# A change to a kernel

A Trainium2 kernel in raw Bass. Each change is traced through the code before it is run; then its result is given, and at the end why.

## The inputs

From the reference program:

~~~python
D_MODEL = 1024
BATCH = 1
SEQ = 1024
DEPTH = 2
GRID_W = 64
HEAD_DIM = D_MODEL // 16
GROUP_W = 4 * HEAD_DIM
MIX_WIDTH = 4 * GROUP_W
N_HEADS_A = 4
N_KV_A = 2
GQA_GROUP = N_HEADS_A // N_KV_A
N_HEADS_B = 4
MLA_Q_RANK = 3 * HEAD_DIM
MLA_KV_RANK = 2 * HEAD_DIM
MLA_NOPE = HEAD_DIM
MLA_ROPE = HEAD_DIM // 2
MLA_V = HEAD_DIM
N_HEADS_C = 4
DIFF_QK = HEAD_DIM // 2
DIFF_V = HEAD_DIM
N_HEADS_D = 4
NA_ROWS_MAX = 8
NA_COLS = 16
D_FF = 4 * D_MODEL
Q_BLOCK = 128
ROPE_BASE = 10000.0
EPS = 1e-6
A_COLS = (N_HEADS_A + 2 * N_KV_A) * HEAD_DIM
B_COLS = MLA_Q_RANK + MLA_KV_RANK + MLA_ROPE
C_COLS = 3 * GROUP_W
D_COLS = 3 * GROUP_W
IN_COLS = A_COLS + B_COLS + C_COLS + D_COLS
SPLITS = (A_COLS, A_COLS + B_COLS, A_COLS + B_COLS + C_COLS)
kernel_name = 'hybrid_parallel_heads_encoder'
_drawn_inputs = setup_inputs
def setup_inputs(seed: int = 0) -> dict:
    key = jax.random.key(seed)
    ks = jax.random.split(key, 26)
    L = DEPTH
    def dense(k, fan_in, fan_out):
        return jax.random.normal(k, (L, fan_in, fan_out), jnp.float32) * fan_in ** -0.5
    def gain(k, dim):
        return 1.0 + 0.02 * jax.random.normal(k, (L, dim), jnp.float32)
    def small(k, shape, sc):
        return sc * jax.random.normal(k, shape, jnp.float32)
    return {
        'x': jax.random.normal(ks[0], (BATCH, SEQ, D_MODEL), jnp.float32),
        'norm_mix_pre': gain(ks[1], D_MODEL),
        'norm_mix_post': gain(ks[2], D_MODEL),
        'norm_mlp_pre': gain(ks[3], D_MODEL),
        'norm_mlp_post': gain(ks[4], D_MODEL),
        'w_in': dense(ks[5], D_MODEL, IN_COLS),
        'a_q_norm': gain(ks[6], HEAD_DIM),
        'a_k_norm': gain(ks[7], HEAD_DIM),
        'b_cq_norm': gain(ks[8], MLA_Q_RANK),
        'b_ckv_norm': gain(ks[9], MLA_KV_RANK),
        'b_w_uq': dense(ks[10], MLA_Q_RANK, N_HEADS_B * (MLA_NOPE + MLA_ROPE)),
        'b_w_ukv': dense(ks[11], MLA_KV_RANK, N_HEADS_B * (MLA_NOPE + MLA_V)),
        'c_lambda_q1': small(ks[12], (L, DIFF_QK), 0.1),
        'c_lambda_k1': small(ks[13], (L, DIFF_QK), 0.1),
        'c_lambda_q2': small(ks[14], (L, DIFF_QK), 0.1),
        'c_lambda_k2': small(ks[15], (L, DIFF_QK), 0.1),
        'd_rel_bias': small(ks[16], (L, N_HEADS_D, 2 * NA_ROWS_MAX - 1, 2 * NA_COLS - 1), 0.1),
        'g_out_a': gain(ks[17], GROUP_W),
        'g_out_b': gain(ks[18], GROUP_W),
        'g_out_c': gain(ks[19], DIFF_V),
        'g_out_d': gain(ks[20], GROUP_W),
        'w_out': dense(ks[21], MIX_WIDTH, D_MODEL),
        'w_up': dense(ks[22], D_MODEL, D_FF),
        'w_down': dense(ks[23], D_FF, D_MODEL),
    }
def setup_inputs(seed=0):
    import zlib
    import numpy as np
    out = dict(_drawn_inputs(seed))
    spreads = {}
    factors = {'norm_mix_post': 2.98,
     'norm_mlp_pre': 3.546,
     'norm_mlp_post': 3.646,
     'a_q_norm': 7.639,
     'a_k_norm': 7.103,
     'b_cq_norm': 8.0,
     'b_ckv_norm': 3.879,
     'c_lambda_q2': 3.657,
     'c_lambda_k2': 2.975,
     'g_out_a': 5.992,
     'g_out_b': 6.314,
     'g_out_c': 8.0,
     'g_out_d': 6.119}
    for name, (base, spread) in spreads.items():
        noise = np.random.default_rng([zlib.crc32(name.encode()), seed]).standard_normal(out[name].shape)
        drawn = base * np.exp(spread * noise) if base else spread * noise
        out[name] = __import__('jax').numpy.asarray(drawn.astype(out[name].dtype))
    for name, factor in factors.items():
        out[name] = (out[name] * factor).astype(out[name].dtype)
    return out
~~~

## The kernel

This version passes the check below. Parts that the changes do not touch are left out, as marked.

~~~python
from contextlib import ExitStack
import itertools
import math
import numpy as np
import concourse.bass as bass
from concourse import mybir
ALU = mybir.AluOpType
ACT = mybir.ActivationFunctionType
AX_X = mybir.AxisListType.X
F32 = mybir.dt.float32
F32R = mybir.dt.float32r
P = 128
SEQ, D, DEPTH = 1024, 1024, 2
NT = SEQ // P
KT = D // P
HALF = 512
HD = 64
GRID_W = 64
NHEAD = 4
B_Q, B_KV, B_ROPE = 3 * HD, 2 * HD, HD // 2
# ... lines 21 to 23 left out
D0 = C0 + 12 * HD
FF = 4 * D
NA_R, NA_C = 8, 16
REL_C = 2 * NA_C - 1
REL_R = 2 * NA_R - 1
# ... lines 29 to 31 left out
MIN_START = 3.0e38
REL_PAD = 256
REL_ROW = REL_N + 2 * REL_PAD
GRID_H = SEQ // GRID_W
STRIP = P // GRID_H
REL_SPAN = REL_ROW + REL_C * GRID_H
SLOPES = [2.0 ** (-8.0 * (h + 1) / NHEAD) for h in range(NHEAD)]
def shape_constants():
# ... lines 40 to 52 left out
    rows = m % P // STRIP
# ... lines 54 to 66 left out
    }
# ... lines 68 to 74 stand in the diff
        self.now, self.by_name = 0, {}
# ... lines 76 to 88 left out
    def take(self, name, shape, dt=F32):
        size = 4 * math.prod(shape[1:])
        for span in self.spans:
            if span[1] - span[0] >= size:
                at, span[0] = span[0], span[0] + -(-size // 32) * 32
                return self.nc.alloc_sbuf_tensor_at(name, shape, dt, offset=self.base + at)
        raise ValueError(f"no room for {name}")
def build(nc, a, out):
    with ExitStack() as ctx:
        S = Sems(ctx, nc)
# ... lines 99 to 112 left out
        h_hi = sb(ctx, "h_hi", [P, KT, SEQ], F32R)
        h_lo = sb(ctx, "h_lo", [P, KT, SEQ], F32R)
        SB_END = 224 * 1024 - 32
        BASE = -(-(SB_END - nc.sbuf_bytes_remaining) // 32) * 32
        TOP = (SB_END - BASE) / 1024
        def arena(*spans):
            return Arena(nc, BASE, *spans)
        rel_scratch = nc.dram_tensor("rel_scratch", (DEPTH, REL_ROW), F32).ap()
        rel_rows = nc.dram_tensor("rel_rows", (DEPTH, P, REL_SPAN), F32).ap()
        cd_qk = nc.dram_tensor("cd_qk", (8, 2, P, SEQ), F32R).ap()
        cd_v = nc.dram_tensor("cd_v", (NT, P, 2 * NHEAD, P), F32R).ap()
        c_mix = nc.dram_tensor("c_mix", (NHEAD, P, NT, HD), F32).ap()
        NPAIR = FF // (2 * P)
# ... lines 126 to 136 left out
        def columns(src):
            return src.rearrange("(k p) n -> p k n", p=P)
        def transposes(pe, dst, src_of, n=8):
# ... lines 140 to 156 left out
        A_FIRST = 6
# ... lines 158 to 163 left out
        def tokens(t):
            return slice(t % NT * P, (t % NT + 1) * P)
        def front_stage(w, vec, wa_h, wa_l, opening):
# ... lines 167 to 173 stand in the diff
                for j, m in enumerate((arena((48, 68)), arena((0, 20)))):
                    ops.append({"q_s": m.take(f"c_q_s{j}", [P, 2, SEQ], F32R), "k_s": m.take(f"c_k_s{j}", [P, 2, SEQ], F32R),
                                "v_s": m.take(f"c_v_s{j}", [P, NT, P], F32R)})
                slots = (arena((20, 28)), arena((28, 36)), arena((68, 76)))
                u_h = [m.take(f"w_h{j}", [P, KT, P], F32R) for j, m in enumerate(slots)]
                u_l = [m.take(f"w_l{j}", [P, KT, P], F32R) for j, m in enumerate(slots)]
                u_raw = arena((76, 80)).take("w_raw", [P, KT, P])
                distance = arena((36, 43.5)).take("distance", [P, 2 * SEQ - P])
                mix_c = arena((43.5, 47.5)).take("mix_c", [P, 2, NT, HD])
# ... lines 183 to 187 left out
                st = arena((132, 140))
                st_h = st.take("p_h", [P, SEQ], F32R)
                st_l = st.take("p_l", [P, SEQ], F32R)
# ... lines 191 to 203 left out
                wv_h = arena((104, 120)).take("w_row_h", [P, KT, HALF], F32R)
# ... lines 205 to 211 stand in the diff
                    x = [m.take(f"x_first{j}", [P, NT // 2, D]) for j, m in enumerate((arena((48, 64)), arena((120, 136))))]
                    junk = arena((64, 68)).take("junk_first", [P, D])
                    gain = arena((40, 44)).take("gain_first", [P, D])
                    hn = [arena(span).take(f"hn_first{j}", [P, D]) for j, span in enumerate(((44, 48), (88, 92)))]
# ... lines 216 to 222 left out
                def unit_out(u):
                    return pair_of_banks(u_ps, 2 * u) if u < 2 else pair_of_banks(t_ps, 0)
                def unit_scale(u):
                    return 1.0 if u % 2 else c_scale[:, u // 2:u // 2 + 1] if u < 4 else -HD ** -0.5
                def s_ps(r):
# ... lines 228 to 234 stand in the diff
                    return (slice(None), n // 2 % 2, slice(b * NT // 2, (b + 1) * NT // 2),
                            slice(n % 2 * P, (n % 2 + 1) * P))
# ... lines 237 to 247 stand in the diff
                    return a_raw[r // 3][:, r % 3, :]
                @block.sync
                def _(sp):
# ... lines 251 to 254 left out
                    def unit(u):
                        if u >= 1:
                            sp.wait_ge(S["w_lo"], u)
                        sp.dma_start(u_raw[:, :, :], columns(w[:, unit_col[u]:unit_col[u] + P])).then_inc(S["w_landed"], 16)
                    def spill_values(t):
                        sp.wait_ge(S["v_lo"], t + 1)
                        sp.dma_start(cd_v[t].bitcast(F32), vt[:, t % 2].bitcast(F32)).then_inc(S[f"v_spilled{t % 2}"], 16)
                    def spill_half(u, j):
                        for part, src in enumerate((st_h, st_l)):
                            sp.dma_start(cd_qk[u, part][:, half(j)].bitcast(F32), src[:, half(j)].bitcast(F32)) \
                                .then_inc(S[f"spilled{j}"], 16)
# ... lines 266 to 268 left out
                            spill_half(u, j)
# ... lines 270 to 293 stand in the diff
                    def load_x():
                        for t in range(NT):
                            sp.dma_start(x[t // 4][:, t % 4, :], strip(a["x"], t)).then_inc(S[f"x_landed{t}"], 16)
                            if t == 0:
# ... lines 298 to 329 left out
                    for t in range(NT):
# ... lines 331 to 333 left out
                        if t == 4:
                            unit(2)
                    if opening:
                        spread_biases()
# ... lines 338 to 373 stand in the diff
                    if not opening:
                        clear_last(pool)
# ... lines 376 to 397 left out
                    def unit_weight_low(u):
                        pool.wait_ge(S["w_hi"], u + 1)
                        nc.gpsimd.tensor_tensor(u_l[u % 3][:, :, :], u_raw[:, :, :], u_h[u % 3][:, :, :], ALU.subtract) \
                            .then_inc(S["w_lo"], 1)
# ... lines 402 to 407 left out
                    for n in range(N_ALL):
# ... lines 409 to 413 left out
                        nc.gpsimd.tensor_tensor(first[:, n % 3, :], first[:, n % 3, :], second[:, n % 2, :],
# ... lines 415 to 422 stand in the diff
                @block.tensor
                def _(pe):
                    def row_product(i, k):
                        for x_, wt in ((h_hi, wv_h), (h_hi, wv_l), (h_lo, wv_h)):
# ... lines 427 to 429 left out
                        if k == KT - 1:
                            last.then_inc(S["row_done"], 1)
# ... lines 432 to 462 left out
                    for u in range(LEAD):
                        pe.wait_ge(S["w_lo"], u + 1)
                        if u < 2:
                            pe.wait_ge(S["row_taken"], NT - 2 + 2 * u)
                        for k in range(KT):
                            last = part_products(unit_out(u), u_h[u % 3][:, k, :], u_l[u % 3][:, k, :], h_hi[:, k, :],
                                                 h_lo[:, k, :], k == 0, k == KT - 1)
                        last.then_inc(S["gemm_done"], 1)
                    def fill(i, lo, hi):
# ... lines 472 to 483 stand in the diff
                    def scores(n, r):
# ... lines 485 to 489 left out
                        if t == 0 and r == 0:
                            pe.wait_ge(S[f"head_landed{h % 2}"], 16 * 9 * (h // 2 + 1))
                        for at in (0, HALF):
                            last = nc.tensor.matmul(s_ps(r)[:, at:at + HALF], ops[h % 2]["q_s"][:, r, tokens(t)],
                                                    ops[h % 2]["k_s"][:, r, at:at + HALF], start=True, stop=True)
                        last.then_inc(S["scores_done"], 1)
                    def turn(n, b):
                        if b == 0:
                            pe.wait_ge(S["combined"], n + 1)
                        if n == 0:
                            pe.wait_ge(S["lo_done"], LEAD)
                        else:
                            pe.wait_ge(S["pt_lo"], 2 * n + b - 1)
                        transposes(pe, t_ps[:, b, :], lambda k: first[:, n % 3, (4 * b + k) * P:(4 * b + k + 1) * P], 4) \
                            .then_inc(S["ptr_done"], 1)
# ... lines 505 to 511 stand in the diff
# ... lines 512 to 514 left out
                        if part == 1:
                            last.then_inc(S["pv_done"], 1)
                    def finish(g):
                        pe.wait_ge(S["ot_done"], g + 1)
# ... lines 519 to 527 stand in the diff
                        if 0 <= n - TURN_LAG < N_ALL:
# ... lines 529 to 540 left out
                def _(act):
                    def row_high(r):
# ... lines 543 to 546 left out
                        nc.scalar.activation(wv_h[:, r, :], row_source(r), ACT.Copy).then_inc(S["row_hi"], 1)
                    def a_row_high(r):
# ... lines 549 to 555 stand in the diff
                        act.wait_ge(S["row_done"], t + 1)
                        if t >= 2:
                            act.wait_ge(S[f"v_spilled{t % 2}"], 16 * (t // 2))
# ... lines 559 to 561 left out
                    def unit_weight_high(u):
                        if u >= 3:
                            act.wait_ge(S["gemm_done"], min(u - 2, LEAD))
                        if u >= 3 + LEAD:
                            act.wait_ge(S["fill_done"], 2 * (u - 2 - LEAD))
                        act.wait_ge(S["w_landed"], 16 * (u + 1))
                        nc.scalar.activation(u_h[u % 3][:, :, :], u_raw[:, :, :], ACT.Copy).then_inc(S["w_hi"], 1)
                    def unit_high(u):
# ... lines 570 to 575 left out
                        else:
                            for j in range(2):
                                act.wait_ge(S[f"spilled{j}"], 32 * u)
                        nc.scalar.activation(st_h[:, :], unit_out(u), ACT.Copy, scale=unit_scale(u)).then_inc(S["hi_done"], 1)
                    def fill_high(i):
# ... lines 581 to 587 stand in the diff
                        nc.scalar.activation(junk[:, :], x[t // 4][:, t % 4, :], ACT.Square,
# ... lines 589 to 669 left out
                    for n in range(N_ALL + VALUE_LAG):
# ... lines 671 to 678 left out
                        if n + 1 < N_ALL:
                            exponential(n + 1, 1)
# ... lines 681 to 688 stand in the diff
                        if n == N_ALL + 1:
                            a_row_high(0)
                        if n == N_ALL + 2:
                            for r in range(1, A_FIRST):
                                a_row_high(r)
                @block.vector
                def _(dve):
# ... lines 696 to 700 left out
                    def value_low(t):
# ... lines 702 to 705 left out
                        dve.sem_inc(S["row_taken"], 1)
                    def low_part(dst, src, hi, u):
                        if u % 2:
                            return nc.vector.tensor_tensor(dst, src, hi, ALU.subtract)
                        return nc.vector.scalar_tensor_tensor(out=dst, in0=src, scalar=unit_scale(u), in1=hi,
                                                              op0=ALU.mult, op1=ALU.subtract)
                    def unit_low(u):
                        dve.wait_ge(S["hi_done"], u + 1)
# ... lines 714 to 720 stand in the diff
                        if t >= 2:
# ... lines 722 to 725 left out
                    def h_low(t):
                        dve.wait_ge(S["h_hi_done"], t + 1)
                        nc.vector.tensor_tensor(h_lo[:, :, tokens(t)], by_feature(x_turned(t)),
                                                h_hi[:, :, tokens(t)], ALU.subtract).then_inc(S["h_lo_done"], 1)
# ... lines 730 to 744 left out
                    def maximum(n, r):
# ... lines 746 to 748 left out
                        nc.vector.tensor_tensor_reduce(out=s_ps(r), in0=s_ps(r),
                                                       in1=distance[:, (SEQ - P) - t * P:(SEQ - P) - t * P + SEQ],
                                                       scale=SLOPES[n // NT], scalar=MIN_START, op0=ALU.add, op1=ALU.min,
# ... lines 752 to 759 left out
                    def divide(g):
                        h = 2 * g // NT
                        dve.wait_ge(S["o_done"], g + 1)
                        dve.wait_ge(S["ratio_done"], 2 * g + 2)
                        if h >= 2 and 2 * g % NT == 0:
                            dve.wait_ge(S["c_spilled"], 16 * (h - 1))
                        nc.vector.tensor_tensor(mix_c[:, h % 2, 2 * g % NT:2 * g % NT + 2, :], o_ps,
                                                rz[:, 0, 2 * g:2 * g + 2].unsqueeze(2).to_broadcast([P, 2, HD]), ALU.mult) \
                            .then_inc(S["pair_done"], 1)
                    if opening:
# ... lines 770 to 773 left out
                    for j in range(2):
                        nc.vector.tensor_tensor_reduce(out=lj[:, j, :], in0=lv[:, 2 * j, :], in1=lv[:, 2 * j + 1, :],
                                                       scale=1.0, scalar=0.0, op0=ALU.mult, op1=ALU.add,
# ... lines 777 to 802 left out
        def rows_stage(w, vec, wq, wkv, A, B, w1_h, w1_l):
            q4, half = HD // 4, B_ROPE // 2
            NA, NB, QK = 8 * HD, B_Q + B_KV + B_ROPE, HD + B_ROPE
            R0, R1 = HD, HD + B_ROPE
            w_rows = (P, HD, P)
            with ExitStack() as c, nc.Block() as block:
# ... lines 809 to 818 left out
                at = arena((104, 128))
# ... lines 820 to 838 left out
                g_b = bt.take("b_gain", [P, B_Q + B_KV])
# ... lines 840 to 846 stand in the diff
                row_col = (A0, B0)
# ... lines 848 to 855 left out
                def unit_out(u):
                    return u_ps[:, 2 * (u % 2):2 * (u % 2) + 2, :].rearrange("p a n -> p (a n)")
# ... lines 858 to 862 left out
                def _(sp):
                    def row(q):
                        part, k = row_of(q)
# ... lines 866 to 882 left out
                    for k, rows in enumerate(w_rows[0:2]):
                        q_rows = wq[k * P:k * P + rows]
                        nope = bw_raw[0:rows, k, 0:2, :].rearrange("p u (h d) -> p (u h) d", h=2)
                        rope = bw_raw[0:rows, k, 2, :].rearrange("p (e d) -> p e d", e=NHEAD)
                        swap = bw_raw[0:rows, k, 3, :].rearrange("p (e d) -> p e d", e=NHEAD)
                        sp.dma_start(nope, q_rows[:, :, 0:HD]).then_inc(S["copy_landed"], 16)
                        sp.dma_start(rope, q_rows[:, :, HD:QK]).then_inc(S["copy_landed"], 16)
                        sp.dma_start(swap[:, :, 0:half], q_rows[:, :, HD + half:QK]).then_inc(S["copy_landed"], 16)
                        sp.dma_start(swap[:, :, half:B_ROPE], q_rows[:, :, HD:HD + half]).then_inc(S["copy_landed"], 16)
                    for j in range(2):
# ... lines 893 to 904 stand in the diff
                            .then_inc(S["stack_landed"], 16)
                    sp.wait_ge(S["rope_lo"], 1)
                    for e in range(NHEAD):
                        for dst, part in ((B["q_h"], rope_h), (B["q_l"], rope_l)):
# ... lines 909 to 914 stand in the diff
                    def row_low(q):
                        part, k = row_of(q)
                        hi, lo = row_dst[part]
# ... lines 918 to 921 left out
                    for k, rows in enumerate(w_rows):
# ... lines 923 to 928 stand in the diff
                        hi, lo = row_dst[i // NT]
                        n = row_width[i // NT]
                        for x, wt in ((h_hi, hi), (h_hi, lo), (h_lo, hi)):
# ... lines 932 to 934 left out
                        if k == KT - 1:
                            last.then_inc(S["row_done"], 1)
# ... lines 937 to 947 left out
                    for k in range(KT):
                        if k >= A_FIRST:
                            pe.wait_ge(S["row_lo"], k - A_FIRST + 1)
                        row_product(0, k)
                        row_product(1, k)
                    for i in range(2, 2 * NT):
                        if i == NT:
                            pe.wait_ge(S["row_lo"], N_ROWS)
                        if i >= 4:
                            pe.wait_ge(S["row_taken"], i - 3)
# ... lines 958 to 964 stand in the diff
                            rows = w_rows[k]
                            last = part_products(dst, bw_h[0:rows, k, j, :], bw_l[0:rows, k, j, :],
                                                 b_h[0:rows, k, :], b_l[0:rows, k, :], k == 0, k == 1)
                        return last
                    def key_unit(j, dst):
                        return part_products(dst, bw_h[:, 2, j, :], bw_l[:, 2, j, :], b_h[:, 2, :], b_l[:, 2, :], True, True)
                    def value_tiles(g, dst):
                        wv_h, wv_l = (x[:, 2, 2:4, :].rearrange("p u d -> p (u d)") for x in (bw_h, bw_l))
                        for i in range(4):
                            out_cols = dst[:, i * 2 * P:(i + 1) * 2 * P]
                            for x, wt in ((b_h, wv_h), (b_h, wv_l), (b_l, wv_h)):
                                last = nc.tensor.matmul(out_cols, x[:, 2, tokens(4 * g + i)], wt,
                                                        start=(x is b_h and wt is wv_h), stop=(x is b_l))
                        return last
                    pe.wait_ge(S["bw_lo"], 3)
                    pe.wait_ge(S["back_lo"], 2 * NT)
# ... lines 981 to 994 stand in the diff
                        part, k = row_of(q)
                        act.wait_ge(S[f"row_landed{q % 2}"], 16 * (q // 2 + 1))
                        nc.scalar.activation(row_dst[part][0][:, k, :], row_source(q), ACT.Copy).then_inc(S["row_hi"], 1)
                    def a_square(t):
                        act.wait_ge(S["row_done"], t + 1)
# ... lines 1000 to 1039 left out
                    def query_high(e):
                        act.wait_ge(S["q_gemm"], e // 2 + 1)
                        nc.scalar.activation(B["q_h"][0:HD, e, :], t_ps[e % 2 * HD:(e % 2 + 1) * HD, e // 2, :], ACT.Copy,
                                             scale=QK ** -0.5).then_inc(S["q_hi"], 1)
                    def key_high(e):
                        act.wait_ge(S["kv_gemm"], e // 2 + 1)
                        nc.scalar.activation(B["k_h"][0:HD, e, :], unit_out(e // 2)[e % 2 * HD:(e % 2 + 1) * HD], ACT.Copy) \
                            .then_inc(S["k_hi"], 1)
                    def head_values_high(g):
                        act.wait_ge(S["tt_done"], g + 1)
                        nc.scalar.activation(head_values(g)[:, :, :, 0:HD], value_products(g), ACT.Copy) \
                            .then_inc(S["tt_hi"], 1)
# ... lines 1052 to 1062 left out
                    for t in range(NT):
                        b_square(t)
# ... lines 1065 to 1079 stand in the diff
                    def after(ins):
# ... lines 1081 to 1105 left out
                        nc.vector.tensor_tensor(A["v_s"][:, :, t, HD:P],
                                                u_ps[:, t % 4, 6 * HD:NA].rearrange("p (k d) -> p k d", k=2),
                                                A["v_s"][:, :, t, 0:HD], ALU.subtract)
# ... lines 1109 to 1137 left out
                            nc.vector.tensor_tensor(A["k_s"][HD:P, :, tokens(j)],
                                                    t_ps[HD:P, j % 2, HALF:6 * P].rearrange("p (h n) -> p h n", h=2),
                                                    A["k_s"][HD:P, :, tokens(j)], ALU.subtract).then_inc(S["back_lo"], 1)
# ... lines 1141 to 1162 left out
                        dve.sem_inc(S["row_taken"], 1)
                        nc.vector.tensor_tensor(xb[:, t % 2, B_Q:B_Q + B_ROPE], b_t1[:, :], b_t2[:, :], ALU.add) \
                            .then_inc(S["b_res"], 1)
                    def rope():
                        dve.wait_ge(S["table_landed"], 16 * 2 * NHEAD)
                        dve.wait_ge(S["rope_gemm"], 1)
                        counted(nc.vector.scalar_tensor_tensor(out=roped[:, :], in0=t_ps[:, 0, :], scalar=QK ** -0.5,
                                                               in1=cs[:, 0, :], op0=ALU.mult, op1=ALU.mult))
                        after(nc.vector.scalar_tensor_tensor(out=t_ps[:, 1, :], in0=t_ps[:, 1, :], scalar=QK ** -0.5,
                                                             in1=cs[:, 1, :], op0=ALU.mult, op1=ALU.mult))
                        nc.vector.tensor_tensor(roped[:, :], roped[:, :], t_ps[:, 1, :], ALU.add) \
                            .then_inc(S["rope_done"], 1)
                    def rope_low():
                        dve.wait_ge(S["rope_hi"], 1)
                        nc.vector.tensor_tensor(rope_l[:, :], roped[:, :], rope_h[:, :], ALU.subtract) \
                            .then_inc(S["rope_lo"], 1)
                    def query_low(e):
                        dve.wait_ge(S["q_hi"], e + 1)
                        nc.vector.scalar_tensor_tensor(out=B["q_l"][0:HD, e, :],
                                                       in0=t_ps[e % 2 * HD:(e % 2 + 1) * HD, e // 2, :], scalar=QK ** -0.5,
                                                       in1=B["q_h"][0:HD, e, :], op0=ALU.mult, op1=ALU.subtract) \
                            .then_inc(S["q_lo"], 1)
# ... lines 1185 to 1188 left out
                    def head_values_low(g):
                        dve.wait_ge(S["tt_hi"], g + 1)
                        nc.vector.tensor_tensor(head_values(g)[:, :, :, HD:P], value_products(g),
                                                head_values(g)[:, :, :, 0:HD], ALU.subtract).then_inc(S["tt_lo"], 1)
# ... lines 1193 to 1200 left out
                    for t in range(NT):
                        b_norm(t)
# ... lines 1203 to 1216 stand in the diff
            n_groups = n_all // 2
# ... lines 1218 to 1227 left out
            with ExitStack() as c, nc.Block() as block:
# ... lines 1229 to 1235 left out
                t_ps = ps(c, f"t_ps_{tag}", [P, 2, HALF])
# ... lines 1237 to 1561 left out
        for layer in range(DEPTH):
# ... lines 1563 to 1598 left out
            def fetch_sums(sp, steps, ahead_of):
                def load(j):
                    if j in ahead_of:
                        ahead_of[j](sp)
                    if j >= 2:
                        sp.wait_ge(S["sums_done"], j - 1)
                    m, c0 = steps[j] // 2, steps[j] % 2 * Q
                    raw, _ = sum_blocks(j)
                    for par in range(2):
                        rows = wd[(2 * m + par) * P:(2 * m + par + 1) * P, :].rearrange("p (h n) -> p h n", h=2)
                        sp.dma_start(raw[:, par], rows[:, :, c0:c0 + Q]).then_inc(S[f"sum_landed{j % 2}"], 16)
                def store(j):
                    sp.wait_ge(S["sums_done"], j + 1)
                    m, c0 = steps[j] // 2, steps[j] % 2 * Q
                    _, dst = sum_blocks(j)
                    for half in range(2):
                        sp.dma_start(down_sums[2 * half:2 * half + 2, m, :, c0:c0 + Q].rearrange("h p n -> p h n"),
                                     dst[:, half]).then_inc(S[f"sums_stored{j % 2}"], 16)
                load(0)
                for j in range(len(steps)):
                    if j + 1 < len(steps):
                        load(j + 1)
                    store(j)
                for b in range(2):
                    sp.wait_ge(S[f"sums_stored{b}"], 32 * ((len(steps) + 1 - b) // 2))
# ... lines 1624 to 1638 left out
            sum_steps = range(0, 2 * NPAIR)
            def fetch_d(sp):
# ... lines 1641 to 1650 left out
            def fetch_biases(sp):
                sp.wait_ge(S["scores_done"], (N_MAPS_A + 2) * NT)
                sp.dma_start(seen[:, :], a["seen"]).then_inc(S["const_landed"], 16)
                sp.wait_ge(rel_copied, 16 * DEPTH)
                for h in range(NHEAD):
                    for s in range(3):
                        at = REL_PAD + h * REL_R * REL_C + (NA_R - 1) * REL_C + NA_C - 1 + (s - 1) * STRIP
                        src = bass.AP(rel_rows.tensor, layer * (P * REL_SPAN) + at,
                                      [[REL_SPAN, P], [REL_C, GRID_H], [1, STRIP]])
# ... lines 1660 to 1668 stand in the diff
                pool.wait_ge(S["const_landed"], 16)
                pool.wait_ge(S["bias_landed"], 16 * 3 * NHEAD)
                for h in range(NHEAD):
# ... lines 1672 to 1682 left out
            def b_map(e):
                QK = HD + B_ROPE
# ... lines 1685 to 2539 left out
~~~

## The check

Each version is built for the chip and then run in the instruction-level simulator with its race detector on. The run must end, and the outputs must be finite and agree with the reference within bounds. A version can fail by a data race, a semaphore race, a deadlock, NaN or inf, wrong values, a read of memory that it has not written, or a refusal by the build. The simulator fills memory that was never written with NaN and refuses most reads of bytes that still belong to an earlier tile. The race detector takes semaphore waits and drains, with what follows from them, as order. Queue order serves between TensorE's matmuls and transposes, except in the row-tile case below; on another engine it does not order a compute instruction's write after an earlier compute instruction's read, whatever the distance. It also counts as data races, when nothing orders them, two engines on one PSUM bank and 32-partition quadrant, reads included; two matmuls from different row tiles of one tiling mode into one bank and quadrant; and two Pool instructions in which different Q7 cores both read or both write the same 16 partitions, the cores being counted from each operand's start partition. A wait on an engine's compute instruction covers its earlier compute instructions. Most reads of SBUF or PSUM bytes last written under another tensor's name are refused, padding included.

## Change 1, to the kernel above

~~~diff
--- before.py
+++ after.py
@@ -68,7 +68,7 @@
     return {k: np.ascontiguousarray(v, dtype=np.float32) for k, v in tables.items()}
 BANK = 76
 N_MAPS_A = 4
-SUMS_IN_A = 17
+SUMS_IN_A = 24
 class Sems:
     def __init__(self, ctx, nc):
         self.banks = [[ctx.enter_context(nc.semaphore(f"event{b}_{i}")) for i in range(BANK)] for b in range(2)]
@@ -167,7 +167,7 @@
             TURN_LAG, VALUE_LAG = 2, 4
             N_ALL = NHEAD * NT
             LEAD = 3
-            FILLS = 2 * (8 - LEAD)
+            UNITS = 7
             W = HD // 2
             with ExitStack() as c, nc.Block() as block:
                 ops = []
@@ -205,7 +205,7 @@
                 wv_l = arena((0, 16)).take("w_row_l", [P, KT, HALF], F32R)
                 v_raw = arena((36, 40)).take("w_row_raw", [P, 2, HALF])
                 vt = arena((80, 88)).take("v_out", [P, 2, 2 * NHEAD, P], F32R)
-                a_raw = [arena(span).take(f"a_row_raw{j}", [P, A_FIRST // 2, HALF]) for j, span in enumerate(((20, 26), (36, 42)))]
+                a_raw = [arena(span).take(f"a_row_raw{j}", [P, A_FIRST // 2, HALF]) for j, span in enumerate(((28, 34), (36, 42)))]
                 u_ps = ps(c, "u_ps_p", [P, 4, HALF])
                 t_ps = ps(c, "t_ps_p", [P, 4, HALF])
                 if opening:
@@ -228,7 +228,8 @@
                     return pair_of_banks(u_ps, 2 * r)
                 ot_ps = t_ps[:, 2, 0:2 * P]
                 o_ps = t_ps[:, 2, 2 * P:2 * P + 2 * HD].rearrange("p (t d) -> p t d", t=2)
-                fill_ps = t_ps[:, 3, :]
+                def fill_ps(i):
+                    return t_ps[:, 2 if i == 1 else 3, :]
                 def turned(b):
                     return t_ps[:, b, :].rearrange("p (k n) -> p k n", k=NT // 2)
                 def place(n, b):
@@ -237,11 +238,16 @@
                 def half(i):
                     return slice(i % 2 * HALF, (i % 2 + 1) * HALF)
                 def fill_part(n):
-                    i = 1 if n == 1 else n // 4 + 1 if n >= 4 and n % 4 == 0 else FILLS
-                    return (i, 0, 3 * KT) if i < FILLS else None
+                    if n < 2:
+                        return 2, 12 * n, 12 * n + 12
+                    if 4 <= n < 28 and (n - 4) % 6 < 5:
+                        at = (n - 4) % 6
+                        return (n - 4) // 6 + 3, 5 * at, min(5 * at + 5, 3 * KT)
+                    if n in (32, 33):
+                        return 7, 12 * (n - 32), 12 * (n - 31)
+                    return None
                 def fill_taken(n):
-                    i = 1 if n == 2 else n // 4 + 1 if n >= 5 and n % 4 == 1 else FILLS
-                    return i if i < FILLS else None
+                    return n if n in (1, 2) else (n - 9) // 6 + 3 if 4 <= n < 28 and n % 6 == 3 else 7 if n == 34 else None
                 def row_source(r):
                     return rows_first[:, r, :] if r < ROWS_FIRST else v_raw[:, r % 2, :]
                 def a_source(r):
@@ -270,24 +276,29 @@
                     def spill_fill(i):
                         sp.wait_ge(S["fill_lo"], i + 1)
                         spill_half(LEAD + i // 2, i % 2)
+                    def stack(h, name, u, order):
+                        for j in range(2):
+                            sp.wait_ge(S[f"spilled{j}"], 32 * (u + 1))
+                        rows = slice(h % 2 * HD, (h % 2 + 1) * HD)
+                        for r, is_lo in enumerate(order):
+                            sp.dma_start(ops[h % 2][name][r * W:(r + 1) * W, :, :].bitcast(F32),
+                                         cd_qk[u, is_lo][rows].rearrange("(m p) n -> p m n", m=2).bitcast(F32)) \
+                                .then_inc(S[f"head_landed{h % 2}"], 16)
+                    def load_queries(h):
+                        stack(h, "q_s", h // 2 * 2, (0, 0, 1, 1))
+                    def load_keys(h):
+                        stack(h, "k_s", h // 2 * 2 + 1, (0, 1, 0, 1))
+                    def load_values(h):
+                        for j in range(2):
+                            sp.wait_ge(S[f"v_spilled{j}"], 16 * (NT // 2))
+                        sp.dma_start(ops[h % 2]["v_s"][:, :, :].bitcast(F32),
+                                     cd_v[:, :, h, :].rearrange("t p d -> p t d").bitcast(F32)) \
+                            .then_inc(S[f"head_landed{h % 2}"], 16)
                     def load_head(h):
-                        units = 2 * (h // 2) + 2
-                        for j in range(2):
-                            sp.wait_ge(S[f"spilled{j}"], 32 * units)
-                            sp.wait_ge(S[f"v_spilled{j}"], 16 * (NT // 2))
-                        if h == 0:
-                            sp.wait_ge(S["row_done"], NT)
-                        if h >= 2:
-                            sp.wait_ge(S["pv_done"], NT // 2 * (h - 1))
-                        dst = ops[h % 2]
-                        rows = slice(h % 2 * HD, (h % 2 + 1) * HD)
-                        for u, name, order in ((units - 2, "q_s", (0, 0, 1, 1)), (units - 1, "k_s", (0, 1, 0, 1))):
-                            for r, is_lo in enumerate(order):
-                                sp.dma_start(dst[name][r * W:(r + 1) * W, :, :].bitcast(F32),
-                                             cd_qk[u, is_lo][rows].rearrange("(m p) n -> p m n", m=2).bitcast(F32)) \
-                                    .then_inc(S[f"head_landed{h % 2}"], 16)
-                        sp.dma_start(dst["v_s"][:, :, :].bitcast(F32), cd_v[:, :, h, :].rearrange("t p d -> p t d").bitcast(F32)) \
-                            .then_inc(S[f"head_landed{h % 2}"], 16)
+                        sp.wait_ge(S["pv_done"], NT // 2 * (h - 1))
+                        load_queries(h)
+                        load_keys(h)
+                        load_values(h)
                     def spill_mix(h):
                         sp.wait_ge(S["pair_done"], NT // 2 * (h + 1))
                         sp.dma_start(c_mix[h], mix_c[:, h % 2]).then_inc(S["c_spilled"], 16)
@@ -338,36 +349,38 @@
                         sp.wait_ge(x_copied, 16 * NT)
                     unit(3)
                     spill_unit(0)
+                    sp.wait_ge(S["row_done"], NT)
+                    load_queries(0)
+                    load_values(0)
                     unit(4)
                     spill_unit(1)
-                    load_head(0)
-                    load_head(1)
+                    load_keys(0)
                     unit(5)
+                    load_queries(1)
+                    load_keys(1)
+                    load_values(1)
                     spill_unit(2)
                     spill_fill(0)
                     unit(6)
                     spill_fill(1)
-                    unit(7)
                     spill_fill(2)
+                    spill_fill(3)
                     load_head(2)
                     spill_mix(0)
-                    spill_fill(3)
                     spill_fill(4)
                     load_head(3)
                     spill_mix(1)
                     spill_fill(5)
                     spill_fill(6)
                     spill_mix(2)
-                    spill_fill(7)
                     sp.wait_ge(S["max_done"], 2 * N_ALL)
-                    sp.wait_ge(S["fill_done"], 8)
+                    sp.wait_ge(S["fill_done"], 4)
                     for r in range(A_FIRST):
                         sp.dma_start(a_source(r), w[r * P:(r + 1) * P, A0:A0 + 8 * HD]).then_inc(S[f"a_row_landed{r // 2}"], 16)
-                    spill_fill(8)
-                    spill_fill(9)
+                    spill_fill(7)
                     spill_mix(3)
                     for j in range(2):
-                        sp.wait_ge(S[f"spilled{j}"], 32 * 8)
+                        sp.wait_ge(S[f"spilled{j}"], 32 * UNITS)
                     sp.wait_ge(S["c_spilled"], 16 * NHEAD)
                 @block.gpsimd
                 def _(pool):
@@ -415,8 +428,6 @@
                                                 ALU.add).then_inc(S["combined"], 1)
                         if n == 4:
                             unit_weight_low(6)
-                        if n == 12:
-                            unit_weight_low(7)
                     for r in range(A_FIRST):
                         a_row_low(r)
                     pool.wait_ge(S["row_lo"], KT + A_FIRST)
@@ -472,12 +483,12 @@
                         u = LEAD + i // 2
                         if lo == 0:
                             pe.wait_ge(S["w_lo"], u + 1)
-                            if i >= 1:
-                                pe.wait_ge(S["fill_lo"], i)
+                            if i >= 2:
+                                pe.wait_ge(S["fill_lo"], 1 if i == 2 else i)
                         for at in range(lo, hi):
                             k, j = at // 3, at % 3
                             wt, x_ = ((u_h, h_hi), (u_h, h_lo), (u_l, h_hi))[j]
-                            last = nc.tensor.matmul(fill_ps, wt[u % 3][:, k, :], x_[:, k, half(i)], start=(at == 0),
+                            last = nc.tensor.matmul(fill_ps(i), wt[u % 3][:, k, :], x_[:, k, half(i)], start=(at == 0),
                                                     stop=(at == 3 * KT - 1))
                         if hi == 3 * KT:
                             last.then_inc(S["fill_done"], 1)
@@ -505,7 +516,9 @@
                     def values(g, part):
                         if part == 0:
                             pe.wait_ge(S["pt_lo"], 4 * g + 4)
-                            if g >= 1:
+                            if g == 0:
+                                pe.wait_ge(S["fill_lo"], 2)
+                            else:
                                 pe.wait_ge(S["pair_done"], g)
                         v = ops[2 * g // NT % 2]["v_s"]
                         for k in range(4 * part, 4 * part + 4):
@@ -519,9 +532,10 @@
                         for j in range(2):
                             last = nc.tensor.matmul(o_ps[:, j, :], ot[:, j * P:(j + 1) * P], fold[:, :], start=True, stop=True)
                         last.then_inc(S["o_done"], 1)
+                    fill(0, 0, 3 * KT)
                     scores(0, 0)
                     scores(0, 1)
-                    fill(0, 0, 3 * KT)
+                    fill(1, 0, 3 * KT)
                     for n in range(N_ALL + VALUE_LAG + 1):
                         if n + 1 < N_ALL:
                             scores(n + 1, 0)
@@ -549,7 +563,7 @@
                         if r == 0:
                             act.wait_ge(S["pv_done"], 3 * NT // 2)
                             act.wait_ge(S["fill_done"], 6)
-                            act.wait_ge(S["w_lo"], 8)
+                            act.wait_ge(S["w_lo"], UNITS)
                         act.wait_ge(S[f"a_row_landed{r // 2}"], 32)
                         nc.scalar.activation(wa_h[:, r, :], a_source(r), ACT.Copy).then_inc(S["row_hi"], 1)
                     def value_high(t):
@@ -581,7 +595,7 @@
                         u = LEAD + i // 2
                         act.wait_ge(S["fill_done"], i + 1)
                         act.wait_ge(S[f"spilled{i % 2}"], 32 * u)
-                        nc.scalar.activation(st_h[:, half(i)], fill_ps, ACT.Copy, scale=unit_scale(u)) \
+                        nc.scalar.activation(st_h[:, half(i)], fill_ps(i), ACT.Copy, scale=unit_scale(u)) \
                             .then_inc(S["fill_hi"], 1)
                     def x_square(t):
                         act.wait_ge(S[f"x_landed{t}"], 16)
@@ -681,8 +695,6 @@
                             scale_sum(n + 1)
                         if n == 4:
                             unit_weight_high(6)
-                        if n == 12:
-                            unit_weight_high(7)
                         s = n - VALUE_LAG
                         if s >= 1 and s % 2 == 1:
                             lift(s // 2)
@@ -714,7 +726,7 @@
                         low_part(st_l[:, :], unit_out(u), st_h[:, :], u).then_inc(S["lo_done"], 1)
                     def fill_low(i):
                         dve.wait_ge(S["fill_hi"], i + 1)
-                        low_part(st_l[:, half(i)], fill_ps, st_h[:, half(i)], LEAD + i // 2).then_inc(S["fill_lo"], 1)
+                        low_part(st_l[:, half(i)], fill_ps(i), st_h[:, half(i)], LEAD + i // 2).then_inc(S["fill_lo"], 1)
                     def x_norm(t):
                         dve.wait_ge(S["x_rooted"], t + 1)
                         after(nc.vector.reciprocal(stat[:, t:t + 1], stat[:, t:t + 1]))
@@ -840,7 +852,14 @@
                 b_t1 = bt.take("b_t1", [P, B_ROPE])
                 b_t2 = bt.take("b_t2", [P, B_ROPE])
                 xb = bt.take("b_xn", [P, 2, 3 * P])
-                cs = arena((48, 56)).take("cos_sin", [P, 2, SEQ])
+                um = arena((48, 64))
+                cs = um.take("cos_sin", [P, 2, SEQ])
+                u_h = um.take("w_h7", [P, KT, P], F32R)
+                u_l = um.take("w_l7", [P, KT, P], F32R)
+                u_raw = arena((76, 80)).take("w_raw7", [P, KT, P])
+                st = arena((134, 142))
+                st_h = st.take("p_h7", [P, SEQ], F32R)
+                st_l = st.take("p_l7", [P, SEQ], F32R)
                 b_st = arena((142, TOP)).take("b_st", [P, 2, NT])
                 u_ps = ps(c, "u_ps_p", [P, 4, HALF])
                 t_ps = ps(c, "t_ps_p", [P, 2, SEQ])
@@ -893,12 +912,16 @@
                         sp.dma_start(bw_raw[:, 2, 2 * j:2 * j + 2, :].rearrange("p u (h d) -> p (u h) d", h=2),
                                      wkv[:, :, j * HD:(j + 1) * HD]).then_inc(S["copy_landed"], 16)
                     sp.wait_ge(S["row_done"], NT)
+                    last_col = D0 + 4 * HD + P
+                    sp.dma_start(u_raw[:, :, :], columns(w[:, last_col:last_col + P])).then_inc(S["w_landed"], 16)
                     for j in range(2):
                         for e in range(NHEAD):
                             sp.dma_start(cs[e * B_ROPE:(e + 1) * B_ROPE, j, :],
                                          a["cos_sin_b"][j * B_ROPE:(j + 1) * B_ROPE, :]).then_inc(S["table_landed"], 16)
-                    sp.wait_ge(S["row_done"], 2 * NT)
                     sp.wait_ge(S["back_lo"], 2 * NT)
+                    sp.wait_ge(S["unit_lo"], 1)
+                    for part, src_ in enumerate((st_h, st_l)):
+                        sp.dma_start(cd_qk[7, part].bitcast(F32), src_[:, :].bitcast(F32)).then_inc(S["spilled"], 16)
                     for dst, part in ((B["k_h"], b_h), (B["k_l"], b_l)):
                         sp.dma_start(dst[R0:R1, :, :].bitcast(F32),
                                      part[R0:R1, 1, :].bitcast(F32).unsqueeze(1).to_broadcast([B_ROPE, NHEAD, SEQ])) \
@@ -909,6 +932,7 @@
                             sp.dma_start(dst[R0:R1, e, :].bitcast(F32), part[e * B_ROPE:(e + 1) * B_ROPE, :].bitcast(F32)) \
                                 .then_inc(S["stack_landed"], 16)
                     sp.wait_ge(S["stack_landed"], 16 * (2 + 2 * NHEAD))
+                    sp.wait_ge(S["spilled"], 32)
                 @block.gpsimd
                 def _(pool):
                     clear_last(pool)
@@ -923,6 +947,8 @@
                         pool.wait_ge(S["bw_hi"], k + 1)
                         nc.gpsimd.tensor_tensor(bw_l[0:rows, k, :, :], bw_raw[0:rows, k, :, :],
                                                 bw_h[0:rows, k, :, :], ALU.subtract).then_inc(S["bw_lo"], 1)
+                    pool.wait_ge(S["w_hi"], 1)
+                    nc.gpsimd.tensor_tensor(u_l[:, :, :], u_raw[:, :, :], u_h[:, :, :], ALU.subtract).then_inc(S["w_lo"], 1)
                 @block.tensor
                 def _(pe):
                     def row_product(i, k):
@@ -958,7 +984,18 @@
                         for k in range(KT):
                             row_product(i, k)
                         turn_back(i - 2)
+                    def unit_half(j):
+                        o, tok = u_ps[:, j, :], slice(j * HALF, (j + 1) * HALF)
+                        for k in range(KT):
+                            for wt, x in ((u_h, h_hi), (u_h, h_lo), (u_l, h_hi)):
+                                last = nc.tensor.matmul(o, wt[:, k, :], x[:, k, tok], start=(k == 0 and x is h_hi and wt is u_h),
+                                                        stop=(k == KT - 1 and wt is u_l))
+                        return last
+                    pe.wait_ge(S["w_lo"], 1)
+                    pe.wait_ge(S["row_taken"], 2 * NT - 2)
+                    unit_half(0)
                     turn_back(2 * NT - 2)
+                    unit_half(1).then_inc(S["unit_done"], 1)
                     turn_back(2 * NT - 1)
                     def query_unit(j, dst):
                         for k in range(2):
@@ -981,14 +1018,15 @@
                     query_unit(2, t_ps[:, 0, :])
                     query_unit(3, t_ps[:, 1, :]).then_inc(S["rope_gemm"], 1)
                     pe.wait_ge(S["row_taken"], 2 * NT)
-                    for j in range(2):
-                        key_unit(j, unit_out(j)).then_inc(S["kv_gemm"], 1)
+                    pe.wait_ge(S["unit_lo"], 1)
+                    for g in range(2):
+                        value_tiles(g, unit_out(g)).then_inc(S["tt_done"], 1)
                     pe.wait_ge(S["rope_done"], 1)
                     for j in range(2):
                         query_unit(j, t_ps[:, j, :]).then_inc(S["q_gemm"], 1)
-                    for g in range(2):
-                        pe.wait_ge(S["k_lo"], 2 * (g + 1))
-                        value_tiles(g, unit_out(g)).then_inc(S["tt_done"], 1)
+                    for j in range(2):
+                        pe.wait_ge(S["tt_lo"], j + 1)
+                        key_unit(j, unit_out(j)).then_inc(S["kv_gemm"], 1)
                 @block.scalar
                 def _(act):
                     def row_high(q):
@@ -1065,15 +1103,20 @@
                         back_high(NT + t - 2)
                         if t == 1:
                             b_weights_high()
+                        if t == 3:
+                            act.wait_ge(S["w_landed"], 16)
+                            nc.scalar.activation(u_h[:, :, :], u_raw[:, :, :], ACT.Copy).then_inc(S["w_hi"], 1)
                     back_high(2 * NT - 2)
                     back_high(2 * NT - 1)
-                    for e in range(NHEAD):
-                        key_high(e)
+                    act.wait_ge(S["unit_done"], 1)
+                    nc.scalar.activation(st_h[:, :], unit_out(0), ACT.Copy).then_inc(S["unit_hi"], 1)
+                    head_values_high(0)
+                    head_values_high(1)
                     rope_high()
                     for e in range(NHEAD):
                         query_high(e)
-                    head_values_high(0)
-                    head_values_high(1)
+                    for e in range(NHEAD):
+                        key_high(e)
                 @block.vector
                 def _(dve):
                     step = [0]
@@ -1203,14 +1246,16 @@
                         back_low(NT + t - 2)
                     back_low(2 * NT - 2)
                     back_low(2 * NT - 1)
+                    dve.wait_ge(S["unit_hi"], 1)
+                    nc.vector.tensor_tensor(st_l[:, :], unit_out(0), st_h[:, :], ALU.subtract).then_inc(S["unit_lo"], 1)
+                    rope()
+                    head_values_low(0)
+                    rope_low()
+                    head_values_low(1)
+                    for e in range(NHEAD):
+                        query_low(e)
                     for e in range(NHEAD):
                         key_low(e)
-                    rope()
-                    rope_low()
-                    for e in range(NHEAD):
-                        query_low(e)
-                    head_values_low(0)
-                    head_values_low(1)
             end_stage()
         def attention_stage(tag, mem, prob_mem, maps, tiles, mix_cols, mix, fetch=None, values_landed=0, pool_work=None):
             n_all = len(maps) * NT
@@ -1660,9 +1705,10 @@
                         sp.dma_start(edge[:, h, s * P:(s + 1) * P].rearrange("p (r c) -> p r c", c=STRIP), src) \
                             .then_inc(S["bias_landed"], 16)
             def fetch_ab(sp):
-                fetch_sums(sp, sum_steps, {SUMS_IN_A: fetch_d, SUMS_IN_A + 10: fetch_biases})
+                fetch_sums(sp, sum_steps, {SUMS_IN_A: fetch_d})
                 for h in range(NHEAD):
                     sp.dma_start(mix[:, :, (8 + h) * HD:(9 + h) * HD], c_mix[h]).then_inc(S["c_landed"], 16)
+                fetch_biases(sp)
                 sp.wait_ge(S["copy_landed"], 16 * 24)
                 sp.wait_ge(S["c_landed"], 16 * NHEAD)
             def mask_bias(pool):
~~~

### Trace

1. Hunks in order.
 - `SUMS_IN_A` 17→24; `FILLS` gone, `UNITS = 7`.
 - `a_raw` 0 moves from (20,26) to (28,34).
 - `fill_ps(i)`: `t_ps` bank 2 for i = 1, else bank 3; new `fill_part`/`fill_taken`.
 - SP: `load_head` split into queries, keys, values; new issue order; unit 7, fills 8 and 9 dropped.
 - Pool/Act: unit 7 weights dropped. PE: fill waits, `values(0)` wait, fill 0 before `scores(0,0)`, fill 1 before the loop.
 - rows_stage: unit 7 done here, with `u_h`, `u_l` (56–64), `u_raw` (76–80), `st_h/st_l` (134–142), semaphores `w_*`, `unit_*`, `spilled`; `u_ps` banks 0, 1; value, query and key order changed.
 - `fetch_biases` moves to the end of `fetch_ab`.

2. Fill schedule. `u = LEAD + i // 2`: i = 0..7 serve units 3..6. Fills 0 and 1 run before the loop. n = 0,1 give i = 2 with 0–12, 12–24. n = 4..8 give i = 3 with 0–5, 5–10, 10–15, 15–20, 20–24; n = 10..14, 16..20, 22..26 give 4, 5, 6; n = 32, 33 give 7. Taken: n = 1→1, 2→2, 9→3, 15→4, 21→5, 27→6, 34→7. Each is taken after its last part. The old fill 9 was already taken at n = 33, so the taking is not confined to n < 32, and the Act loop runs to 35. Every product is covered once. Fill 0's taking is in left-out lines, as it was.

3. Does a fill overwrite an unread bank? Fill 2 reuses bank 3 and waits `fill_lo` ≥ 1, so fill 0 is out. Fill i ≥ 3 waits `fill_lo` ≥ i. Fill 1 alone sits in bank 2, shared with `ot_ps` and `o_ps`; `values(0, 0)` waits `fill_lo` ≥ 2. Bank 3 carries no other accumulation group while a fill is split. Unit 2 uses `pair_of_banks(t_ps, 0)`, banks 0 and 1, so fill 0 before the scores does not touch it. Closed by those waits.

4. Weight slots. Unit 6 uses slot 0, after unit 3; `unit_weight_high(6)` waits `fill_done` ≥ 2*(6-2-3) = 2, fills 0 and 1. Units 4 and 5 keep slots 1 and 2. `a_raw[0]` at 28–34 lies in slot 1 (28–36), last read by unit 4's fills 2 and 3; SP waits `fill_done` ≥ 4, exactly those. `a_raw[1]` overlaps `distance`, closed by `max_done` ≥ 64. `a_row_high(0)` waits `fill_done` ≥ 6, unit 5 in slot 2, and `w_lo` ≥ 7, the new last raw read. All match.

5. Can SP's order and the spills lock? `fill_high(i)` waits `spilled{i%2}` ≥ 32u. Fill 2 (u = 4) needs 128 on half 0: `spill_fill(0)`, before `unit(6)`. Fill 3 needs `spill_fill(1)`, after `unit(6)`, which waits only `w_lo` ≥ 6. Fill 4 needs `spill_fill(2)`, fill 5 `spill_fill(3)`, both before `load_head(2)`. Fill 6 needs `spill_fill(4)`, behind `pv_done` ≥ 4 and `pair_done` ≥ 4, near n = 12, well before n = 27. Fill 7 needs `spill_fill(5)`, behind `pv_done` ≥ 8 and `pair_done` ≥ 8, near n = 20. Act at n = 33 waits for `a_row_landed`; SP gets there after `spill_fill(6)` (n = 27), `pair_done` ≥ 12 and `max_done` 64, none of which needs later Act work. Final count 32*7 = 224 per half: three units plus four fills. No cycle among these.

6. Head loads. Head 0 gets 4 + 1 + 4 = 9 increments of 16, and head 1 the same, matching `16 * 9 * (h // 2 + 1)`. Heads 0 and 1 overwrite opening tiles and `wv_l`; `row_done` ≥ NT is awaited before `load_queries(0)` and stands before head 1 too. Units are even for queries, odd for keys, as before. Heads 2 and 3 wait `pv_done` 4 and 8; the earlier head's scores precede those on PE, so no increment reaches a pending earlier wait. Closed.

7. Could fill 2 at n = 0 block PE? It waits `w_lo` ≥ 5 and `fill_lo` ≥ 1. SP's `unit(4)` needs `w_lo` ≥ 4, Act's unit 4 rounding needs `gemm_done` ≥ 2; both come before the loop's work. If Act or Pool handled unit 4 or fill 0 only after scores of n = 2, this could lock. Where those calls stand is left out. Units 6 and 7 had their calls at n = 4 and 12 with only slots to wait for, so early calls for 3, 4, 5 fit, but this stays unproved.

8. Unit 7 weights in rows_stage. SP waits `row_done` ≥ NT before the raw load into 76–80; Act's `u_h` waits `w_landed`; Pool's `u_l` waits `w_hi`; PE waits `w_lo`. Each byte is written under its own name before it is read. The first group of row weights is dead by `row_done` = 8. Columns D0 + 256 + 128 are the second pair of D's keys; odd units scale by 1.0, so plain Copy and subtract agree. Whether a left-out tile shares 56–64 or 134–142 cannot be read. The printed order helps: `rope()` follows `unit_lo` on DVE, and `st_h` is written after `back_high(15)`.

9. Unit 7 PSUM. Halves go to `u_ps` banks 0 and 1, last held by rows 12 and 13; PE waits `row_taken` ≥ 14. Rows 14 and 15 in banks 2 and 3 may still be read, by other engines in other banks. Each half starts with k = 0, u_h, h_hi and stops with k = 7, u_l. Act reads after `unit_done`, DVE after `unit_hi`. The PSUM rules in the Trainium skill forbid two engines on one bank and quadrant; those chains keep them apart. The DVE subtract has one PSUM input, which is legal.

10. Can PE wait for ever before `turn_back(14)`? `w_lo` needs Act at t = 3, rows of B already computed, and SP past `row_done` 8. `row_taken` 14 comes from `b_norm(5)`, whose inputs precede. Neither needs turn 14. No cycle.

11. The new tail. PE: rope units, then `row_taken` ≥ 16 and `unit_lo` ≥ 1, values into banks 0–1 and 2–3, then `rope_done`, queries, then keys behind `tt_lo` 1 and 2. Act: unit, values, rope, queries, keys. DVE: unit, rope, values 0, rope low, values 1, queries, keys. `rope()` needs only `rope_gemm`, issued before the `unit_lo` wait; `rope_low` needs Act past both value highs, which need PE's `tt_done` 2, not DVE. `tt_lo` 2 then frees the keys. Act on group 1 and DVE on group 0 use different banks; adjacent e use different quadrants. Completes. The value destinations are written earlier than before; their addresses are left out.

12. Spill of unit 7. SP waits `unit_lo` ≥ 1, writes `cd_qk[7]`, and awaits `spilled` ≥ 32 before the stage ends, so the later D fetch reads written DRAM. The removed `row_done` ≥ 16 wait is implied by `back_lo` ≥ 16.

13. Biases. `SUMS_IN_A + 10` would be 34, past the 32 steps, so `fetch_biases` is called after the sums. It keeps `scores_done` ≥ 48. Pool's `mask_bias` waits `bias_landed`; if Pool ran it before its last sums, SP would wait `sums_done` and lock. Pool's order is left out, so this is open but not shown.

14. Weighing. No printed line yields a fault. The riskiest new access is unit 7's product into `u_ps` banks 0 and 1 amid B's rows, closed by `pe.wait_ge(S["row_taken"], 2 * NT - 2)` and, before reuse, `pe.wait_ge(S["unit_lo"], 1)`. What remains is hidden placement: an overlapping tile, or a lock through Pool's order. The forecast is a pass.

Verdict before the run: it passes the check (chance of passing: 71 in 100).

### Result

The version failed with a semaphore race.

~~~text
SemaphoreRace: DVE (I-3042) waits for semaphore $130 event0_30 >= 16, which can be met by SP (I-267) (incremented it to 16) and also by SP (I-288) (incremented it to 32): on hardware the wait may pass after either.
~~~

## Trying a fix

The DVE wait fits `divide(8)`, which asks `c_spilled` >= 16; SP's I-267 and I-288 fit the copies of `spill_mix(0)` and `spill_mix(1)`. Between them lie three instructions of `spill_fill(4)`, sixteen of `load_head(3)` and one wait, so the ids differ by 21, as printed. `spill_mix(1)` waits `pair_done` >= 8, given by `divide(7)`, so it can precede the wait in `divide(8)`; nothing in between proves the first copy finished. Formerly `spill_fill(3)` followed `spill_mix(0)`, and `fill_high(5)` waited for it at n = 17: likely the lost order. Now `spill_fill(4)` follows, awaited only at n = 27. `divide(12)` likely has the same gap: `spill_fill(5)` is awaited only at n = 34. The repair must order each copy after the preceding increment; `spill_mix` does that for every head.

~~~diff
--- before.py
+++ after.py
@@ -302,4 +302,6 @@
                     def spill_mix(h):
                         sp.wait_ge(S["pair_done"], NT // 2 * (h + 1))
+                        if h >= 1:
+                            sp.wait_ge(S["c_spilled"], 16 * h)
                         sp.dma_start(c_mix[h], mix_c[:, h % 2]).then_inc(S["c_spilled"], 16)
                     def load_x():
~~~

SP now sees `c_spilled` at 16, 32 and 48 before it issues the copies that raise it to 32, 48 and 64. Each later increment is thus ordered after those the DVE waits count, for `divide(8)` and `divide(12)` alike. The new wait asks only for a copy already issued, so it adds no cycle, count or space. The remaining risk is a hidden second fault: Pool's order around `mask_bias`, or an overlapping tile in `rows_stage`. Chance of passing: 77 in 100.

The patched version passed the check.

The pass confirms that ordering the stores in `spill_mix` removes the race, and it covers `divide(8)` and `divide(12)` together, neither tested alone; the patched version was not run on a chip. The patch cures the fault and keeps the change. It gives up overlap between consecutive `c_mix` stores on SP. The wait at h = 3 is more than needed, since no DVE wait asks for 48. Nor did the repair have to order each copy after the preceding increment: a copy ordered after the DVE wait would have been safe too. That the older fills gave the lost order rests partly on left-out lines.

## Why change 1 failed

For a wait for at least a count, an uncounted increment is safe if it is ordered after the wait or after the increments that the wait counted. Here the second store's increment was ordered after neither.

The Trainium skill, "DMA: Bandwidth & Descriptors", gives the hazard: two DMAs in flight on one semaphore can fill the count before the first has landed. A chip could then overwrite `mix_c` slot 0 while it is still being read (not run).

The trace in hindsight. Step 5 had the deciding numbers, "Fill 6 needs `spill_fill(4)`" at n = 27 and `pair_done` ≥ 8 "near n = 20", but used them only to look for a deadlock. Step 6 checked shared counts for the head loads alone. No step examined `dve.wait_ge(S["c_spilled"], 16 * (h - 1))`, or asked which later wait showed that `spill_mix(0)` had completed.

Comparing the old fill taken at n = 17 with the new one at n = 27, against `divide(7)`, would have shown the lost order. For the next pair, old fill 7 at n = 25 came before `divide(11)`, while the new one comes at n = 34. Step 14 therefore wrongly found no fault in the printed lines. Step 11 is also wrong that `rope()` needs only `rope_gemm`: it waits for `table_landed` too, but SP issues those loads before its own wait on `unit_lo`, so no lock follows. The open points of steps 7, 8 and 13 did not fail in the patched version.

To carry over. When DMAs are reordered on a queue or their consumers rescheduled, recheck every semaphore shared by several DMAs: for each wait that leaves some of their increments uncounted, find what orders those after the wait, or after the increments that the wait counts.
